# A change to a kernel

A Trainium2 kernel in raw Bass. Each change is traced through the code before it is run; then its result is given, and at the end why.

## The inputs

From the reference program:

~~~python
D_MODEL = 1024
BATCH = 1
SEQ = 256
DEPTH = 2
DEC_BATCH = 8
DEC_SEQ = 1
PAST_LEN = 1024
PAGE_SIZE = 128
HEAD_DIM = 64
D_MIX = D_MODEL
A_HEADS = 4
A_WIDTH = A_HEADS * HEAD_DIM
A_BRANCHES = ((128, 1), (512, 4), (2048, 16))
A_WIN = max(w for w, _ in A_BRANCHES)
B_HEADS = 8
B_KV_HEADS = 2
B_GROUP = B_HEADS // B_KV_HEADS
B_WIDTH = B_HEADS * HEAD_DIM
B_KV_WIDTH = B_KV_HEADS * HEAD_DIM
CMP_BLK = 32
SEL_BLK = 64
CMP_PER_SEL = SEL_BLK // CMP_BLK
N_SEL = 16
B_WIN = 512
FORCE_BONUS = 16.0
C_WIDTH = D_MIX - A_WIDTH - B_WIDTH
C_BLOCKS = 4
C_BLK = C_WIDTH // C_BLOCKS
CONV_W = 4
LRU_C = 8.0
D_FF = 2816
ALPHA = (2 * DEPTH) ** 0.25
BETA = (8 * DEPTH) ** -0.25
ROPE_THETA = 10000.0
Q_BLK = 128
EPS = 1e-5
SCALE = HEAD_DIM ** -0.5
IN_SPLITS = (A_WIDTH, A_WIDTH, A_WIDTH, B_WIDTH, B_KV_WIDTH, B_KV_WIDTH, B_KV_WIDTH, B_KV_WIDTH, B_KV_WIDTH, B_KV_WIDTH, 3 * B_HEADS, C_WIDTH, C_WIDTH)
IN_IS_VALUE = (0, 0, 1, 0, 0, 1, 0, 1, 0, 1, 0, 0, 0)
~~~

The reference program's inputs, by name, type and shape:

~~~text
x_prompt: float32 [1, 256, 1024]
x_sample: float32 [8, 1, 1024]
cache_a_kv: float32 [2, 8, 1024, 2, 4, 64]
cache_bc_kv: float32 [2, 80, 128, 2, 2, 64]
cache_bs_kv: float32 [2, 80, 128, 2, 2, 64]
cache_bw_kv: float32 [2, 8, 512, 2, 2, 64]
state_c_h: float32 [2, 8, 256]
state_c_conv: float32 [2, 8, 3, 256]
page_table: int32 [8, 8]
w_in: float32 [2, 1024, 2584]
b_gate: float32 [2, 24]
cmp_wk: float32 [2, 32, 64]
cmp_wv: float32 [2, 32, 64]
out_g_a: float32 [2, 256]
out_g_b: float32 [2, 512]
out_g_c: float32 [2, 256]
conv_w: float32 [2, 4, 256]
conv_b: float32 [2, 256]
lru_wr: float32 [2, 4, 64, 64]
lru_br: float32 [2, 256]
lru_wi: float32 [2, 4, 64, 64]
lru_bi: float32 [2, 256]
lru_lam: float32 [2, 256]
w_out: float32 [2, 1024, 1024]
ln_g: float32 [2, 3, 1024]
ln_b: float32 [2, 3, 1024]
ffn_wg: float32 [2, 2, 1024, 2816]
ffn_wu: float32 [2, 2, 1024, 2816]
ffn_wd: float32 [2, 2, 2816, 1024]
~~~

## The kernel

This version passes the check below. Parts that the changes do not touch are left out, as marked.

~~~python
from contextlib import ExitStack
import concourse.bass as bass
from concourse import mybir
P = 128
D_MODEL = 1024
SEQ = 256
DEPTH = 2
DEC = 8
PAST = 1024
PAGE = 128
PAGES = PAST // PAGE
HD = 64
D_FF = 2816
# ... lines 14 to 22 left out
TOK = SEQ + DEC
KC = D_MODEL // P
FC = D_FF // P
TT = SEQ // P
N_TOKEN_MAJOR = 2048
N_GATES = 24
C_COL = N_TOKEN_MAJOR + N_GATES
AQ, AK, AV, BQ, BC, BS, BW = 0, 256, 512, 768, 1280, 1536, 1792
SLOTS = 3
SLOT = 4096
GROUP = 256
FFN_GROUPS = D_FF // GROUP
FFN_USES = FFN_GROUPS + KC
MIX_USES = 5 + 2
LAYER_USES = 2 * FFN_USES + MIX_USES
assert LAYER_USES % SLOTS == 0
WIN_USE, WOUT_USE = FFN_USES, FFN_USES + 5
LOOPED = FFN_GROUPS // SLOTS
HALF = DEC // 2
RING = HALF
RING_W = PAGES * 256 + 4 * 256 + 2 * 512
# ... lines 44 to 53 left out
V_START = KC + DEPTH
V_LAYER = 2 + 12 + 1 + 3 + 5 + 1 + 1 + 2 * (2 * HALF + 3 + 3)
A_LAYER = 2 + 4 + 5 + 2 * (1 + 10) + 2 * 2 * HALF
# ... lines 57 to 75 left out
    def next(self, sem, by=1):
# ... lines 77 to 80 left out
def build(nc, x_prompt, x_sample, cache_a_kv, cache_bc_kv, cache_bs_kv, cache_bw_kv, state_c_h, state_c_conv,
# ... lines 82 to 87 left out
    with ctx:
# ... lines 89 to 92 left out
        def rounded(name, over, first, shape):
            return nc.alloc_sbuf_tensor_at(name, shape, F32R, offset=placed[over] + 4 * first)
        def sem(name):
            return ctx.enter_context(nc.semaphore(name))
        consts = sb("consts", [P, TABLE_COLS])
        weights = sb("weights", [P, SLOTS, SLOT])
        ring = sb("ring", [P, RING, RING_W])
# ... lines 100 to 106 left out
        gate_w = sb("gate_w", [P, KC, N_GATES])
# ... lines 108 to 114 left out
        shared = sb("shared", [P, 12560])
        at = [0]
        def carve(cols, reset=None):
# ... lines 118 to 128 left out
        feats = carve(10 * TOK).rearrange("p (c t) -> p c t", c=10)
# ... lines 130 to 165 left out
        samples = z_flat[0:DEC, 0:2048]
        def table_of(name, rows_=P):
            a, b = TABLE[name]
# ... lines 169 to 176 stand in the diff
            a = free_ring[0]
            free_ring[0] += cols
            assert free_ring[0] <= RING_W
            return ring[:, SLOTS, a:a + cols]
        carve_ring(KC * TOK)
# ... lines 182 to 188 stand in the diff
            return weights[:, k % SLOTS, half_of(k, half)]
# ... lines 190 to 196 stand in the diff
            return weights[:, k % SLOTS, :]
        def rows_of(t):
            if t < TT:
                return P, slice(t * P, (t + 1) * P), tokens[:, t, :]
            return DEC, slice(SEQ, TOK), samples
        banks = [ctx.enter_context(nc.psum_tensor(f"bank{i}", [P, 512], F32)) for i in range(8)]
        consts_in, table_in, x_in, rows_in, page_in = sem("consts_in"), sem("table_in"), sem("x_in"), sem("rows_in"), sem("page_in")
        small_in, gate_w_in, lru_w_in = sem("small_in"), sem("gate_w_in"), sem("lru_w_in")
        landed = [sem(f"landed{i}") for i in range(SLOTS)]
        ring_in = [sem(f"ring_in{i}") for i in range(RING)]
        ring_used = sem("ring_used")
        bc_in = [sem(f"bc_in{i}") for i in range(2)]
        bc_weighted, bc_used = sem("bc_weighted"), sem("bc_used")
        cleared, warm_ready, eps_ready = sem("cleared"), sem("warm_ready"), sem("eps_ready")
        v_full, v_free = sem("v_full"), sem("v_free")
        a_full, a_free = sem("a_full"), sem("a_free")
        s_full, s_free = sem("s_full"), sem("s_free")
        gate_full, up_full, silu_done, hidden_done = sem("gate_full"), sem("up_full"), sem("silu_done"), sem("hidden_done")
        y_full, z_done, sq_done, stat_done = sem("y_full"), sem("z_done"), sem("sq_done"), sem("stat_done")
        lam_ready, lam_exp, var_done, std_done, norm_done, x_ready = sem("lam_ready"), sem("lam_exp"), sem("var_done"), sem("std_done"), sem("norm_done"), sem("x_ready")
        tok_ready, gates_raw, gates_ready = sem("tok_ready"), sem("gates_raw"), sem("gates_ready")
        xc_ready, gate_r, lru_f, lru_s, gelu_ready, finals_ready = (
            sem("xc_ready"), sem("lru_gates"), sem("lru_f"), sem("lru_s"), sem("gelu_ready"), sem("finals_ready"))
        prod_ready, cmp_ready, masked, exps, probs_ready, pv_done = (
            sem("prod_ready"), sem("cmp_ready"), sem("masked"), sem("exps"), sem("probs_ready"), sem("pv_done"))
# ... lines 222 to 227 stand in the diff
        s_masked, s_exps, imp_ready, s_probs, s_pt, outs_ready, sub_done, mean_done = (
            sem("s_masked"), sem("s_exps"), sem("imp_ready"), sem("s_probs"), sem("s_pt"),
            sem("outs_ready"), sem("sub_done"), sem("mean_done"))
        rms_sq, rms_stat, rms_std, yn_ready = sem("rms_sq"), sem("rms_stat"), sem("rms_std"), sem("yn_ready")
        vec, act_own = sem("vector_step"), sem("scalar_step")
        stage_ready, rows_stored, states_stored, y_stored = (
            sem("stage_ready"), sem("rows_stored"), sem("states_stored"), sem("y_stored"))
        state_ready = sem("state_ready")
# ... lines 236 to 249 stand in the diff
            bc_count, ring_count = [0], [0]
            sp.dma_start(pt_sb[:, :], page_table.rearrange("b p -> (b p)").unsqueeze(0)).then_inc(page_in, 16)
            sp.dma_start(stage[:, 0:TT, :], x_prompt[0].rearrange("(t p) d -> p t d", p=P)).then_inc(x_in, 16)
# ... lines 253 to 272 stand in the diff
                for dst, src in parts:
                    sp.dma_start(dst, src).then_inc(landed[k % SLOTS], 16)
            def ffn_parts(l, j, k, col):
                dst = slot(k).rearrange("p (w c f) -> p w c f", w=2, c=KC)
                return [(dst[:, i, :, :], w[l, j].rearrange("(c p) f -> p c f", p=P)[:, :, col])
                        for i, w in enumerate((ffn_wg, ffn_wu))]
            def load_ring(l, b, parts=range(4)):
                s = b % RING
                for part in parts:
                    if part == 0:
                        ring_count[0] += 1
                        if ring_count[0] > RING:
                            sp.wait_ge(ring_used, ring_count[0] - RING)
                    if part < 2:
                        for p in range(part * 4, part * 4 + 4):
                            page = sp.value_load(pt_sb[0:1, b * PAGES + p:b * PAGES + p + 1], min_val=0, max_val=n_pool - 1)
                            sp.dma_start(ring[:, s, p * 256:(p + 1) * 256],
                                         cache_bs_kv[l, bass.ds(page, 1)].rearrange("o r a h d -> (o r) (a h d)"))\
                                .then_inc(ring_in[s], 16)
                    if part == 2:
                        sp.dma_start(ring[:, s, 2048:3072].rearrange("p (t n) -> p t n", t=4),
                                     cache_bw_kv[l, b].rearrange("(t p) a h d -> p t (a h d)", p=P)).then_inc(ring_in[s], 16)
                    if part == 3:
                        rows_a = cache_a_kv[l, b].rearrange("r a h d -> r (a h d)")
                        sp.dma_start(ring[:, s, 3072:3584], rows_a[PAST - P:PAST, :]).then_inc(ring_in[s], 16)
                        sp.dma_start(ring[0:96, s, 3584:4096],
                                     rows_a[512:896, :].rearrange("(p s) n -> p s n", s=4)[:, 0, :]).then_inc(ring_in[s], 16)
                        sp.dma_start(ring[96:P, s, 3584:4096],
                                     rows_a[0:512, :].rearrange("(p s) n -> p s n", s=16)[:, 0, :]).then_inc(ring_in[s], 16)
            def load_bc(l, b, part):
                n = bc_count[0]
                bc_count[0] += 1
                if n >= 2:
                    sp.wait_ge(bc_used, n - 1)
# ... lines 307 to 312 left out
            def ffn(l, j, base):
                for g in range(SLOTS):
                    load_slot(l, base + g, ffn_parts(l, j, base + g, slice(g * GROUP, (g + 1) * GROUP)))
                    if l + j + g == 0:
                        sp.dma_start(consts[:, 2 * P:], table[:, 2 * P:]).then_inc(table_in, 16)
                with sp.Fori(1, LOOPED) as i:
                    for s in range(SLOTS):
                        sp.wait_ge(up_full, (2 * l + j) * FC + 2 * (s - SLOTS + 1) + i * (2 * SLOTS))
                        for dst, src in ffn_parts(l, j, base + s, bass.ds(i * (SLOTS * GROUP) + s * GROUP, GROUP)):
                            sp.dma_start(dst, src).then_inc(landed[(base + s) % SLOTS], 16)
# ... lines 323 to 330 left out
            for l in range(DEPTH):
                ffn(l, 0, 0)
                w = w_in[l].rearrange("(c p) n -> p c n", p=P)
                def load_w_in(g):
                    col = slice((g - 1) * 512, g * 512) if g else slice(C_COL, C_COL + 512)
                    dst = slot(WIN_USE + g).rearrange("p (c n) -> p c n", c=KC)
                    load_slot(l, WIN_USE + g, [(dst[:, a:a + 4, :], w[:, a:a + 4, col]) for a in (0, 4)])
# ... lines 338 to 347 stand in the diff
                    sp.wait_ge(v_full, V_START + (l - 1) * V_LAYER + 15)
                sp.dma_start(gate_w[:, :, :], w[:, :, N_TOKEN_MAJOR:C_COL]).then_inc(gate_w_in, 16)
                load_w_in(1)
                load_w_in(2)
                load_pages(2, 5)
                load_w_in(3)
# ... lines 354 to 360 stand in the diff
                    col = slice(g * 512, (g + 1) * 512)
                    rows_b = wo[256:768, col].rearrange("(k g d) n -> k d g n", k=2, g=4)
                    load_slot(l, WOUT_USE + g, [
                        (dst[:, 0:2, :], wo[0:256, col].rearrange("(c p) n -> p c n", p=P)),
                        (dst[0:HD, 2:6, :], rows_b[0]), (dst[HD:P, 2:6, :], rows_b[1]),
                        (dst[:, 6:8, :], wo[768:1024, col].rearrange("(c p) n -> p c n", p=P))])
                for b in range(HALF, DEC):
                    load_ring(l, b)
                sp.wait_ge(mix_ready, l + 1)
                ffn(l, 1, WOUT_USE + 2)
        @block.gpsimd
        def _(pool):
# ... lines 373 to 394 left out
            for l in range(DEPTH):
# ... lines 396 to 400 left out
                pool.dma_start(gate_bias[:, l, :], b_gate[l].unsqueeze(0).to_broadcast([P, N_GATES])).then_inc(small_in, 16)
            def subtract_mean(n):
                pool.wait_ge(mean_done, n + 1)
                for c in pool_chunks(n):
                    nc.gpsimd.tensor_tensor(z[:, c, :], z[:, c, :], mean_sb[:, :], ALU.subtract).then_inc(sub_done, 1)
            for l in range(DEPTH):
# ... lines 407 to 421 left out
                for col, width, out_p, out_s in ((AK, 512, a_prompt, a_sample), (BC, 256, bc_prompt, bc_sample),
# ... lines 423 to 427 left out
                    pool.dma_start(dst, tokens[:, :, col:col + width]).then_inc(rows_stored, 16)
                    pool.dma_start(out_s[l, :, 0].rearrange("b a h d -> b (a h d)"),
                                   samples[:, col:col + width]).then_inc(rows_stored, 16)
                subtract_mean(3 * l + 1)
                subtract_mean(3 * l + 2)
            for half in range(2):
                col = slice(half * 512, (half + 1) * 512)
                pool.wait_ge(stage_ready, 3 * (half + 1))
                pool.dma_start(y_prompt[0].rearrange("(t p) d -> p t d", p=P)[:, :, col], stage[:, 0:TT, col]).then_inc(y_stored, 16)
                pool.dma_start(y_sample.rearrange("b s d -> (b s) d")[:, col], stage[0:DEC, TT, col]).then_inc(y_stored, 16)
            pool.wait_ge(rows_stored, 16 * 8 * DEPTH)
            pool.wait_ge(states_stored, 16 * 4 * DEPTH)
            pool.wait_ge(y_stored, 64)
        @block.tensor
        def _(pe):
# ... lines 443 to 458 left out
            mm = nc.tensor.matmul
# ... lines 460 to 463 left out
            for c in range(KC):
                out = bank_v()
                for t in range(3):
                    r, col, _ = rows_of(t)
                    last = nc.tensor.transpose(out[:, col], stage[0:r, t, c * P:(c + 1) * P], ident[0:r, 0:r])
                last.then_inc(v_full, 1)
            def turn_rows():
                pe.wait_ge(rows_in, 16 * 15 * DEPTH)
                for l in range(DEPTH):
                    out = bank_v()
                    nc.tensor.transpose(out[:, 0:72], rows[0:72, 2 * l, :], ident[0:72, 0:72])
                    nc.tensor.transpose(out[:, 128:192], rows[0:64, 2 * l + 1, :], ident[0:64, 0:64]).then_inc(v_full, 1)
            def wait_x(l, phase, c=KC - 1):
                pe.wait_ge(x_ready, KC * (3 * l + phase) + c + 1)
            def ffn(l, j, base):
                f = 2 * l + j
                pe.wait_ge(v_free, made.now("v tiles"))
                def group(k, done, n0):
                    for q in range(2):
                        if not isinstance(n0, int) or f or n0 + q >= 2:
                            pe.wait_ge(hidden_done, n0 + (f * FC + q - 1))
                        for i, full in ((0, gate_full), (1, up_full)):
                            if q == 0:
                                pe.wait_ge(low_done, done + (i + 1))
# ... lines 488 to 505 stand in the diff
                    pe.wait_ge(table_in, 16)
# ... lines 507 to 513 stand in the diff
                            if g == 0:
                                pe.wait_ge(hidden_ready, f * FC + c + 1)
                            last = product(out, wh[:, i, :], wl[:, i, :], hidden_high[:, c, :], hidden_low[:, c, :],
                                           c == 0, c == FC - 1)
                    return last
                residual(3 * l + 2 * j, down)
            def product(out, w_high, w_low, v_high, v_low, start, stop):
                mm(out, w_low, v_high, start=start, stop=False)
                mm(out, w_high, v_low, start=False, stop=False)
                return mm(out, w_high, v_high, start=False, stop=stop)
            def residual(n, y_chunk):
                def stats(g):
                    pe.wait_ge(sq_done, n * KC + g + 1)
                    mm(banks[6][:, 0:TOK], mean_w, z[:, g, :], start=(g == 0), stop=(g == KC - 1), skip_group_check=True)
                    mm(banks[7][:, 0:TOK], mean_w, ln_squares[:, g % 2, :], start=(g == 0), stop=(g == KC - 1),
                       skip_group_check=True).then_inc(stat_done, 1)
                for g in range(KC):
                    if g >= 2:
                        pe.wait_ge(z_done, n * KC + g - 1)
                    y_chunk(g, banks[4 + g % 2][:, 0:TOK]).then_inc(y_full, 1)
# ... lines 534 to 536 left out
            def mix(l):
                compressed = [0]
                def compress():
                    m = compressed[0]
                    compressed[0] += 1
                    b, half = m // 2, m % 2
                    pe.wait_ge(bc_weighted, l * 2 * DEC + m + 1)
                    for i in range(4):
                        page = half * 4 + i
                        row = (b % HALF) * CMP
                        last = part(banks[4][row:row + CMP, (b // HALF) * 256:(b // HALF + 1) * 256],
# ... lines 548 to 574 stand in the diff
                        pe.wait_ge(lru_w_in, 16 * 8 * (l + 1))
                        pe.wait_ge(xc_ready, l + 1)
                        for c in range(2):
                            for i in range(2):
                                out = bank_a()
                                mm(out[:, 0:TOK], lru_w[:, c * 2 + i, :], xc[:, c, :], start=True, stop=True)\
                                    .then_inc(a_full, 1)
                    if g == 2:
# ... lines 583 to 585 left out
                        nc.tensor.transpose(out[0:36, P:2 * P], finals[:, 1, :], ident).then_inc(v_full, 1)
                        compress()
                        pe.wait_ge(gate_w_in, 16 * (l + 1))
                        for t in range(3):
# ... lines 590 to 596 stand in the diff
                for n, col_t in enumerate((AQ, AQ + P, AK, AK + P, BQ, BQ + P, BQ + 2 * P, BQ + 3 * P, BS, BW)):
                    out = bank_v() if n % 2 else bank_a()
                    for t in range(3):
                        r, col, src = rows_of(t)
                        last = nc.tensor.transpose(out[:, col], src[:, col_t:col_t + P], ident[0:r, 0:r])
                    last.then_inc(v_full if n % 2 else a_full, 1)
                feats_tiles[:] = made.now(a_full), made.now("v tiles")
# ... lines 604 to 616 left out
                def project(g, out):
                    k = WOUT_USE + g // 4
                    if g % 4 == 0:
                        pe.wait_ge(landed[k % SLOTS], landed_value(l, k))
# ... lines 621 to 629 left out
            def prompt_start(l):
# ... lines 631 to 639 left out
                last.then_inc(v_full, 1)
# ... lines 641 to 644 left out
                last.then_inc(v_full, 1)
                pe.wait_ge(cmp_ready, l + 1)
            def prompt_block(l, qb, ua, ub):
# ... lines 648 to 661 left out
                    def turn(u):
# ... lines 663 to 669 left out
                        last.then_inc(a_full, 1)
# ... lines 671 to 777 left out
            def sample_values(l, hf):
# ... lines 779 to 791 left out
                nc.tensor.transpose(out[0:DEC, 2 * RA:3 * RA], own_p[0:RA, 16:24], ida).then_inc(v_full, 1)
                pe.wait_ge(s_pt, n + 1)
                out_b, out_a = bank_v(), bank_v()
                for b in range(HALF):
                    rows8, cols = slice(b * 8, b * 8 + 8), slice(b * P, (b + 1) * P)
# ... lines 797 to 814 left out
                for b in range(HALF):
                    cols = slice(b * P, (b + 1) * P)
# ... lines 817 to 820 left out
                last.then_inc(v_full, 1)
# ... lines 822 to 825 left out
            for half in range(2):
                wait_x(DEPTH, 0, half * 4 + 3)
                for t in range(3):
                    r, col, _ = rows_of(t)
# ... lines 830 to 832 left out
                    last.then_inc(v_full, 1)
        @block.scalar
        def _(act):
            made = Tally()
            go = nc.scalar.activation
            act.wait_ge(warm_ready, 1)
            def bank_a():
                n = made.next(a_full)
                act.wait_ge(a_full, n)
# ... lines 842 to 847 left out
            def split_high(k, value):
                act.wait_ge(landed[k % SLOTS], value)
                for half in range(2):
                    go(high(k, half), raw(k, half), ACT.Copy).then_inc(high_done, 1)
            def square_chunks(n, ahead):
                go(warm[:, :], warm[:, :], ACT.Sqrt)
                for g in range(KC):
                    ahead(g)
                    act.wait_ge(z_done, n * KC + g + 1)
                    if n * KC + g >= 2:
                        act.wait_ge(stat_done, n * KC + g - 1)
                    go(ln_squares[:, g % 2, :], z[:, g, :], ACT.Square).then_inc(sq_done, 1)
                norm(n)
            def norm(n):
                l, i = n // 3, n % 3
                act.wait_ge(var_done, n + 1)
                go(rstd[:, 0, :], rstd[:, 0, :], ACT.Sqrt).then_inc(std_done, 1)
                for c in range(KC):
                    act.wait_ge(norm_done, n * KC + c + 1)
# ... lines 867 to 874 stand in the diff
                f = 2 * l + j
                base = j * (WOUT_USE + 2)
                if f == 0:
                    split_high(0, landed_value(0, 0))
                def group(g, i=None):
                    k = base + g + 1
                    for q in range(2):
                        if q == 0:
                            value = landed_value(l, k)
                            act.wait_ge(landed[k % SLOTS], value if i is None else i * 32 + value)
                        go(high(k, q), raw(k, q), ACT.Copy).then_inc(high_done, 1)
                        n = f * FC + 2 * g + q
                        act.wait_ge(gate_full, n + 1 if i is None else i * (2 * SLOTS) + (n + 1))
                        if i is not None or n >= 2:
                            act.wait_ge(hidden_ready, n - 1 if i is None else i * (2 * SLOTS) + (n - 1))
                        go(silu[:, q, :], banks[2 * q][:, 0:TOK], ACT.Silu).then_inc(silu_done, 1)
                for g in range(SLOTS):
                    group(g)
                with act.Fori(1, LOOPED) as i:
                    for g in range(SLOTS):
                        group(g, i)
                for g in range(LOOPED * SLOTS, FFN_GROUPS):
                    group(g)
                if f == 0:
                    act.wait_ge(lam_ready, 1)
                    go(rstd[:, 0, 0:4], rstd[:, 0, 0:4], ACT.Exp).then_inc(lam_exp, 1)
# ... lines 901 to 913 stand in the diff
                        go(dst[:, c, :], ps[:, 0:TOK], ACT.Sigmoid,
                           bias=params[:, l, 66 + 2 * i + c:67 + 2 * i + c]).then_inc(a_free, 1)
                act.wait_ge(a_free, made.now(a_full))
                for c in range(2):
# ... lines 918 to 931 stand in the diff
                prompt_block(l, 0, 0, 10)
                prompt_block(l, 1, 0, SPLIT)
# ... lines 934 to 941 left out
                for c in range(KC):
                    if c >= 2:
                        act.wait_ge(rms_stat, l * KC + c - 1)
                    go(squares[:, c % 2, :], mixed[:, c, :], ACT.Square).then_inc(rms_sq, 1)
# ... lines 946 to 950 left out
                def ahead(g):
                    if g == 1:
                        act.wait_ge(ring_used, 2 * HALF * (l + 1))
                        split_high(WOUT_USE + 2, landed_value(l, WOUT_USE + 2))
                square_chunks(3 * l + 1, ahead)
            def prompt_block(l, qb, ua, ub):
                nk = (qb + 1) * P
                done = (2 * l + qb) * 10
                if ua == 0:
                    act.wait_ge(masked, done + (2 * l + qb) + 1)
                    go(pc[:, :], pc[:, :], ACT.Exp).then_inc(exps, 1)
# ... lines 962 to 969 left out
                def evac(u):
# ... lines 971 to 974 left out
                    go(probs_t[:, (done + u) % 2, 0:n], ps[:, 0:n], ACT.Copy).then_inc(a_free, 1)
                exp_unit(ua)
                if ua == 0:
# ... lines 978 to 980 left out
                    go(pc_t[0:HD, :], ps[0:HD, 0:P], ACT.Copy).then_inc(a_free, 1)
# ... lines 982 to 985 left out
            def sample_scores(l, hf):
# ... lines 987 to 992 left out
                for b in range(HALF):
                    for i in (1, 3):
# ... lines 995 to 998 left out
                        go(key_t[:, m % 4, :], ps[:, :], ACT.Copy).then_inc(a_free, 1)
# ... lines 1000 to 1007 left out
        def _(dve):
            made = Tally()
            ttr = nc.vector.tensor_tensor_reduce
            tt, ts, stt, copy = nc.vector.tensor_tensor, nc.vector.tensor_scalar, nc.vector.scalar_tensor_tensor, nc.vector.tensor_copy
            reduce = nc.vector.tensor_reduce
            def bank_v(full=v_full, value=None):
                n = made.next("v tiles")
                dve.wait_ge(full, made.next(v_full) if value is None else value)
# ... lines 1016 to 1029 left out
            def low_x(c):
                tt(x_low[:, c, :], x[:, c, :], x_high[:, c, :].bitcast(F32), ALU.subtract).then_inc(low_x_ready, 1)
            for c in range(KC):
                ps = bank_v()
                copy(x[:, c, :], ps[:, 0:TOK])
                free_v(copy(x_high[:, c, :], ps[:, 0:TOK]))
                if c:
                    dve.wait_ge(v_free, c)
                    low_x(c - 1)
# ... lines 1039 to 1048 stand in the diff
                for l in range(DEPTH):
                    ps = bank_v()
                    copy(params[:, l, :], ps[:, 0:72])
# ... lines 1052 to 1057 left out
                tt(e, lam, s1, ALU.min).then_inc(lam_ready, 1)
# ... lines 1059 to 1071 left out
            def residual(n, factor, ahead):
                for g in range(KC):
                    ahead(g)
                    dve.wait_ge(y_full, n * KC + g + 1)
                    stt(z[:, g, :], banks[4 + g % 2][:, 0:TOK], factor, x[:, g, :], ALU.mult, ALU.add).then_inc(z_done, 1)
                dve.wait_ge(stat_done, (n + 1) * KC)
# ... lines 1078 to 1081 left out
                step(tt(v, banks[7][:, 0:TOK], rstd[:, 1, :], ALU.subtract))
                ts(v, v, 0.0, EPS / ALPHA ** 2, ALU.max, ALU.add).then_inc(var_done, 1)
                dve.wait_ge(std_done, n + 1)
                step(nc.vector.reciprocal(v, v))
                for c in range(KC):
                    if c in pool_chunks(n):
                        dve.wait_ge(sub_done, pool_chunks_to(n, c))
# ... lines 1089 to 1110 stand in the diff
                            value = i * (2 * SLOTS) + value
                            n_th = bass.ds(i * (2 * SLOTS) + n, 1)
                        else:
                            n_th = slice(n, n + 1)
                        h, both = silu[:, q, :], silu[:, q:q + 1, :]
                        dve.wait_ge(silu_done, value)
                        dve.wait_ge(up_full, value)
                        tt(h, h, banks[2 * q + 1][:, 0:TOK], ALU.mult).then_inc(hidden_done, 1)
                        dve.wait_ge(hidden_done, value)
                        copy(hidden_high[:, n_th, :], both).then_inc(hidden_high_done, 1)
                        dve.wait_ge(hidden_high_done, value)
                        tt(hidden_low[:, n_th, :], both, hidden_high[:, n_th, :].bitcast(F32), ALU.subtract)\
                            .then_inc(hidden_ready, 1)
# ... lines 1124 to 1126 left out
                for g in range(SLOTS):
                    group(g)
                with dve.Fori(1, LOOPED) as i:
                    for g in range(SLOTS):
                        group(g, i)
                for g in range(LOOPED * SLOTS, FFN_GROUPS):
                    group(g)
                if f == 0:
# ... lines 1135 to 1143 stand in the diff
                sin = table_of("sin", r)[:, t * HD:(t + 1) * HD].unsqueeze(1)
                src = ps[0:r, col:col + heads * HD].rearrange("p (h d) -> p h d", h=heads)
                t1 = rope_t[0:r, 0, 0:heads * HD].rearrange("p (h d) -> p h d", h=heads)
                t2 = rope_t[0:r, 1, 0:heads * HD].rearrange("p (h d) -> p h d", h=heads)
                hf = HD // 2
                tt(t1, src, cos.to_broadcast([r, heads, HD]), ALU.mult)
                tt(t2[:, :, 0:hf], src[:, :, hf:HD], sin[:, :, 0:hf].to_broadcast([r, heads, hf]), ALU.mult)
                step(tt(t2[:, :, hf:HD], src[:, :, 0:hf], sin[:, :, hf:HD].to_broadcast([r, heads, hf]), ALU.mult))
                return tt(dst, t1, t2, ALU.add)
            def mix(l):
                par = params[:, l, :]
                if l == 0:
                    dve.wait_ge(small_in, 16 * 17 * DEPTH)
                    dve.wait_ge(table_in, 16)
                weighted = [0]
                def weight():
                    k = l * 2 * DEC + weighted[0]
                    weighted[0] += 1
# ... lines 1162 to 1167 stand in the diff
                    copy(conv_x[:, c, 3:259], ps[:, 0:SEQ])
                    copy(conv_s[:, c, :, 0:3], states[:, l, c * 24:c * 24 + 24].rearrange("p (b j) -> p b j", b=DEC))
                    free_v(copy(conv_s[:, c, :, 3], ps[:, SEQ:TOK]))
# ... lines 1171 to 1173 left out
                for c in range(2):
                    for j in range(4):
                        wj = par[:, 56 + 2 * j + c:57 + 2 * j + c]
                        for dst, src in ((xc[:, c, 0:SEQ], conv_x[:, c, j:j + SEQ]), (xc[:, c, SEQ:TOK], conv_s[:, c, :, j])):
                            if j == 0:
                                mark(ts(dst, src, wj, par[:, 64 + c:65 + c], ALU.mult, ALU.add))
                            else:
                                mark(stt(dst, src, wj, dst, ALU.mult, ALU.add))
                        settle()
                dve.sem_inc(xc_ready, 1)
# ... lines 1184 to 1189 stand in the diff
                        bq = tok[:, BQ:BQ + 512].rearrange("p (g k d) -> p g k d", g=4, k=2)
                        if g == 0:
                            last = rope(ps, 0, 8, heads(AQ, 8), t, r)
                        elif g == 1:
                            rope(ps, 256, 4, bq[:, :, 0, :], t, r)
                            last = copy(tok[:, AV:AV + 256], ps[0:r, 0:256])
                        elif g == 2:
# ... lines 1197 to 1234 left out
                    if g == 2:
# ... lines 1236 to 1240 left out
                        for t in range(3):
                            r, _, _ = rows_of(t)
                            ps = bank_v()
                            free_v(tt(gates[0:r, t, :], ps[0:r, 0:N_GATES], gate_bias[0:r, l, :], ALU.add))
# ... lines 1245 to 1250 stand in the diff
                prompt_start(l)
                sample_scores(l, 0)
# ... lines 1253 to 1265 left out
                    stt(mixed[:, c, :], mixed[:, c, :], par[:, 48 + c:49 + c], rstd[:, g, :], ALU.mult, ALU.mult)\
                        .then_inc(yn_ready, 1)
# ... lines 1268 to 1274 stand in the diff
                n_s[0] += 1
                dve.wait_ge(s_full, n_s[0])
                return banks[5 + (n_s[0] - 1) % 3]
            def prompt_start(l):
                settle()
                for t in range(TT):
                    mark(tt(prod_c[:, t, 0:256], tokens[:, t, BC:BC + 256], cmp_w[:, l, :], ALU.mult))
# ... lines 1282 to 1291 left out
                dve.wait_ge(a_full, l * A_LAYER + 11)
# ... lines 1293 to 1299 left out
            def prompt_block(l, qb, ua, ub):
# ... lines 1301 to 1306 left out
                    if ua == 0:
                        for k in range(2):
                            ps = bank_s()
                            stt(pc[:, :].rearrange("p (g k n) -> p g k n", g=4, k=2)[:, :, k, :],
                                ps[:, 0:32].rearrange("p (g n) -> p g n", g=4), SCALE, vis_add[:, 0:4, :],
                                ALU.mult, ALU.add).then_inc(s_free, 1)
                        dve.wait_ge(s_free, n_s[0])
                        step(reduce(mx, p3, AX_X, ALU.max))
                        tt(p3, p3, mx.unsqueeze(2).to_broadcast([P, 8, 8]), ALU.subtract).then_inc(masked, 1)
# ... lines 1316 to 1322 left out
                    def norm_unit(u):
# ... lines 1324 to 1330 left out
                        tt(pr, pr, st[:, 4:6].unsqueeze(2).to_broadcast([P, 2, nk]), ALU.mult).then_inc(probs_ready, 1)
# ... lines 1332 to 1358 left out
            def sample_scores(l, hf):
# ... lines 1360 to 1364 left out
                for k in range(2):
                    half = slice(k * HD, (k + 1) * HD)
# ... lines 1367 to 1429 left out
            def sample_values(l, hf):
# ... lines 1431 to 1465 left out
                for k in range(2):
                    half = slice(k * HD, (k + 1) * HD)
# ... lines 1468 to 1490 left out
def shape_table():
# ... lines 1492 to 1506 left out
    half = HD // 2
# ... lines 1508 to 1554 left out
~~~

## The check

Each version is built for the chip and then run in the instruction-level simulator with its race detector on. The run must end, and the outputs must be finite and agree with the reference within bounds. A version can fail by a data race, a semaphore race, a deadlock, NaN or inf, wrong values, a read of memory that it has not written, or a refusal by the build. The simulator fills memory that was never written with NaN and refuses most reads of bytes that still belong to an earlier tile. The race detector takes semaphore waits and drains, with what follows from them, as order. Queue order serves between TensorE's matmuls and transposes, except in the row-tile case below; on another engine it does not order a compute instruction's write after an earlier compute instruction's read, whatever the distance. It also counts as data races, when nothing orders them, two engines on one PSUM bank and 32-partition quadrant, reads included; two matmuls from different row tiles of one tiling mode into one bank and quadrant; and two Pool instructions in which different Q7 cores both read or both write the same 16 partitions, the cores being counted from each operand's start partition. A wait on an engine's compute instruction covers its earlier compute instructions. Most reads of SBUF or PSUM bytes last written under another tensor's name are refused, padding included.

## Change 1, to the kernel above

~~~diff
--- before.py
+++ after.py
@@ -169,8 +169,10 @@
             return consts[0:rows_, a:b]
         assert RING_W == SLOT and SLOTS < RING
         x_high = rounded("x_high", "z", 0, [P, KC, TOK])
+        mix_x_high = rounded("mix_x_high", "shared", TT * 2048 + 2 * TOK, [P, KC, TOK])
+        mix_x_low = rounded("mix_x_low", "x", 0, [P, KC, TOK])
         x_low = rounded("x_low", "ring", SLOTS * RING_W, [P, KC, TOK])
-        w_high = rounded("w_high", "ring", 0, [P, SLOTS, SLOT])
+        w_high = rounded("w_high", "ring", 0, [P, RING, SLOT])
         w_low = rounded("w_low", "weights", 0, [P, SLOTS, SLOT])
         free_ring = [0]
         def carve_ring(cols):
@@ -182,7 +184,7 @@
         ln_squares = carve_ring(2 * TOK).rearrange("p (c t) -> p c t", c=2)
         rows = carve_ring(2 * DEPTH * P).rearrange("p (l n) -> p l n", l=2 * DEPTH)
         def half_of(k, half):
-            down = (k % (WOUT_USE + 2)) >= FFN_GROUPS
+            down = (k % (WOUT_USE + 2)) >= FFN_GROUPS and not WIN_USE <= k < WOUT_USE
             n = (FC * P if down else SLOT) // 2
             return slice(half * n, (half + 1) * n)
         def raw(k, half):
@@ -190,7 +192,8 @@
         def low(k, half):
             return w_low[:, k % SLOTS, half_of(k, half)]
         def high(k, half):
-            return w_high[:, k % SLOTS, half_of(k, half)]
+            place = 2 + (k - WIN_USE) % 2 if WIN_USE <= k < WOUT_USE else k % SLOTS
+            return w_high[:, place, half_of(k, half)]
         ident = table_of("ident")
         mean_w = table_of("mean")
         def slot(k):
@@ -222,6 +225,7 @@
         mix_ready = sem("mix_ready")
         high_done, low_done, low_x_ready, high_x_ready = (
             sem("high_done"), sem("low_done"), sem("low_x_ready"), sem("high_x_ready"))
+        x_restored = sem("x_restored")
         hidden_high_done, hidden_ready = sem("hidden_high_done"), sem("hidden_ready")
         q_ready, cmp_full, cmp_out = sem("q_ready"), sem("cmp_full"), sem("cmp_out")
         kt_used, scores_read = sem("kt_used"), sem("scores_read")
@@ -236,14 +240,28 @@
         landed_at, landed_layer = landed_counts()
         def landed_value(l, k):
             return l * landed_layer[k % SLOTS] + landed_at[k]
-        def halves_before(l, j, u):
-            return 2 * ((2 * l + j) * FFN_USES + u)
-        def feeds_ffn(n):
-            return n % 3 != 0 and n < 3 * DEPTH - 1
+        def halves_before(l, k):
+            return 2 * (l * (LAYER_USES - 2) + (k if k < WOUT_USE else k - 2))
+        def split_x(n):
+            return n < 3 * DEPTH - 1
         def pool_chunks(n):
-            return [c for c in range(KC) if feeds_ffn(n) or c % 3]
+            return [c for c in range(KC) if split_x(n) or c % 3]
         def pool_chunks_to(n, c):
             return sum(len(pool_chunks(m)) for m in range(n)) + len([i for i in pool_chunks(n) if i <= c])
+        def used(l, k):
+            if k < 0:
+                l, k = l - 1, k + LAYER_USES
+            if k == WIN_USE:
+                return a_full, l * A_LAYER + 2
+            if k <= WIN_USE + 4 and k > WIN_USE:
+                return v_full, V_START + l * V_LAYER + (5, 8, 11, 18)[k - WIN_USE - 1]
+            if k in (WOUT_USE, WOUT_USE + 1):
+                return y_full, (3 * l + 1) * KC + 4 * (k - WOUT_USE + 1)
+            j = k > WOUT_USE
+            g = k - (WOUT_USE + 2) * j
+            if g < FFN_GROUPS:
+                return up_full, (2 * l + j) * FC + 2 * (g + 1)
+            return y_full, (3 * l + 2 * j) * KC + g - FFN_GROUPS + 1
         block = ctx.enter_context(nc.Block())
         @block.sync
         def _(sp):
@@ -253,20 +271,6 @@
             sp.dma_start(stage[0:DEC, TT, :], x_sample.rearrange("b s d -> (b s) d")).then_inc(x_in, 16)
             sp.dma_start(consts[:, 0:2 * P], table[:, 0:2 * P]).then_inc(consts_in, 16)
             sp.wait_ge(page_in, 16)
-            def used(l, k):
-                if k < 0:
-                    l, k = l - 1, k + LAYER_USES
-                if k == WIN_USE:
-                    return a_full, l * A_LAYER + 2
-                if k <= WIN_USE + 4 and k > WIN_USE:
-                    return v_full, V_START + l * V_LAYER + (5, 8, 11, 18)[k - WIN_USE - 1]
-                if k in (WOUT_USE, WOUT_USE + 1):
-                    return y_full, (3 * l + 1) * KC + 4 * (k - WOUT_USE + 1)
-                j = k > WOUT_USE
-                g = k - (WOUT_USE + 2) * j
-                if g < FFN_GROUPS:
-                    return up_full, (2 * l + j) * FC + 2 * (g + 1)
-                return y_full, (3 * l + 2 * j) * KC + g - FFN_GROUPS + 1
             def load_slot(l, k, parts):
                 if l * LAYER_USES + k >= SLOTS:
                     sp.wait_ge(*used(l, k - SLOTS))
@@ -338,10 +342,12 @@
                 def load_pages(a, b):
                     for m in range(a, b):
                         load_bc(l, m // 2, m % 2)
-                        if m >= 2:
-                            if m == 2 + 4 * SLOTS:
-                                sp.wait_ge(stat_done, (3 * l + 1) * KC)
+                        if 2 <= m < 10:
                             load_ring(l, (m - 2) // 4, [(m - 2) % 4])
+                        if m == 13:
+                            sp.wait_ge(*used(l, WIN_USE + 3))
+                        if m >= 13:
+                            load_ring(l, 3, [m - 13])
                 load_pages(0, 2)
                 load_w_in(0)
                 if l:
@@ -354,7 +360,9 @@
                 load_pages(5, 8)
                 load_w_in(4)
                 load_pages(8, 2 * DEC)
-                load_ring(l, HALF - 1, (2, 3))
+                load_ring(l, 3, [3])
+                sp.wait_ge(*used(l, WIN_USE + 4))
+                load_ring(l, 2)
                 wo = w_out[l]
                 for g in range(2):
                     dst = slot(WOUT_USE + g).rearrange("p (c n) -> p c n", c=KC)
@@ -488,18 +496,18 @@
                             wh, wl = (w(k, i).rearrange("p (c f) -> p c f", c=KC) for w in (high, low))
                             for c in range(KC):
                                 if isinstance(n0, int) and n0 + q + i == 0:
-                                    pe.wait_ge(low_x_ready, f * KC + c + 1)
+                                    pe.wait_ge(low_x_ready, (3 * l + 2 * j) * KC + c + 1)
                                 last = product(banks[2 * q + i][:, 0:TOK], wh[:, c, q * P:(q + 1) * P],
                                                wl[:, c, q * P:(q + 1) * P], x_high[:, c, :], x_low[:, c, :],
                                                c == 0, c == KC - 1)
                             last.then_inc(full, 1)
                 for g in range(SLOTS):
-                    group(base + g, halves_before(l, j, g), 2 * g)
+                    group(base + g, halves_before(l, base + g), 2 * g)
                 with pe.Fori(1, LOOPED) as i:
                     for s in range(SLOTS):
-                        group(base + s, i * (2 * SLOTS) + halves_before(l, j, s), i * (2 * SLOTS) + 2 * s)
+                        group(base + s, i * (2 * SLOTS) + halves_before(l, base + s), i * (2 * SLOTS) + 2 * s)
                 for g in range(LOOPED * SLOTS, FFN_GROUPS):
-                    group(base + g, halves_before(l, j, g), 2 * g)
+                    group(base + g, halves_before(l, base + g), 2 * g)
                 if f == 0:
                     pe.wait_ge(hidden_done, FC)
                     turn_rows()
@@ -507,7 +515,7 @@
                 def down(g, out):
                     k = base + FFN_GROUPS + g
                     for half in range(2):
-                        pe.wait_ge(low_done, halves_before(l, j, FFN_GROUPS + g) + half + 1)
+                        pe.wait_ge(low_done, halves_before(l, k) + half + 1)
                         wh, wl = (w(k, half).rearrange("p (c d) -> p c d", d=P) for w in (high, low))
                         for i in range(FC // 2):
                             c = half * (FC // 2) + i
@@ -548,27 +556,30 @@
                                     table_of("selw")[:, 28 - 4 * page:60 - 4 * page], bc_pages[:, m % 2, i, :],
                                     start=(page == 0), stop=(page == 7))
                     last.then_inc(bc_used, 1)
+                def parts_of(k, c, cols):
+                    half, i = c // 4, c % 4
+                    if i == 0:
+                        pe.wait_ge(low_done, halves_before(l, k) + half + 1)
+                    return (w(k, half).rearrange("p (c n) -> p c n", c=4)[:, i, cols] for w in (high, low))
                 k = WIN_USE
-                w = slot(k).rearrange("p (c n) -> p c n", c=KC)
-                pe.wait_ge(landed[k % SLOTS], landed_value(l, k))
                 for m in range(4):
                     out = bank_v() if m < 2 else bank_a()
                     for c in range(KC):
                         if m == 0:
-                            wait_x(l, 1, c)
-                        last = mm(out[:, 0:TOK], w[:, c, m * P:(m + 1) * P], x[:, c, :], start=(c == 0), stop=(c == KC - 1))
+                            pe.wait_ge(low_x_ready, (3 * l + 1) * KC + c + 1)
+                        last = product(out[:, 0:TOK], *parts_of(k, c, slice(m * P, (m + 1) * P)),
+                                       mix_x_high[:, c, :], mix_x_low[:, c, :], c == 0, c == KC - 1)
                     last.then_inc(v_full if m < 2 else a_full, 1)
                     if m >= 2:
                         compress()
                 for g in range(4):
                     k = WIN_USE + 1 + g
-                    w = slot(k).rearrange("p (c n) -> p c n", c=KC)
-                    pe.wait_ge(landed[k % SLOTS], landed_value(l, k))
                     for t in range(3):
                         r, col, _ = rows_of(t)
                         out = bank_v()
                         for c in range(KC):
-                            last = mm(out[0:r, :], x[:, c, col], w[:, c, :], start=(c == 0), stop=(c == KC - 1))
+                            last = product(out[0:r, :], mix_x_high[:, c, col], mix_x_low[:, c, col],
+                                           *parts_of(k, c, slice(0, 512)), c == 0, c == KC - 1)
                         last.then_inc(v_full, 1)
                         compress()
                     if g == 0:
@@ -590,7 +601,8 @@
                             r, col, _ = rows_of(t)
                             out = bank_v()
                             for c in range(KC):
-                                last = mm(out[0:r, 0:N_GATES], x[:, c, col], gate_w[:, c, :], start=(c == 0), stop=(c == KC - 1))
+                                mm(out[0:r, 0:N_GATES], mix_x_high[:, c, col].bitcast(F32), gate_w[:, c, :], start=(c == 0), stop=False)
+                                last = mm(out[0:r, 0:N_GATES], mix_x_low[:, c, col].bitcast(F32), gate_w[:, c, :], start=False, stop=(c == KC - 1))
                             last.then_inc(v_full, 1)
                         compress()
                 pe.wait_ge(tok_ready, 12 * (l + 1))
@@ -867,8 +879,8 @@
                     affine = dict(bias=params[:, l, 24 + i * 8 + c:25 + i * 8 + c],
                                   scale=params[:, l, i * 8 + c:i * 8 + c + 1])
                     go(x[:, c, :], z[:, c, :], ACT.Identity, **affine).then_inc(x_ready, 1)
-                    if feeds_ffn(n):
-                        go(x_high[:, c, :], z[:, c, :], ACT.Identity, **affine).then_inc(high_x_ready, 1)
+                    if split_x(n):
+                        go((x_high if i else mix_x_high)[:, c, :], z[:, c, :], ACT.Identity, **affine).then_inc(high_x_ready, 1)
                 if i != 0 and n < 3 * DEPTH - 1:
                     go(warm[:, :], warm[:, :], ACT.Silu)
             def ffn(l, j):
@@ -901,13 +913,21 @@
                 def ahead(g):
                     if g < KC - 1:
                         split_high(base + FFN_GROUPS + g + 1, landed_value(l, base + FFN_GROUPS + g + 1))
-                    elif j and l < DEPTH - 1:
+                    elif not j:
+                        split_high(WIN_USE, landed_value(l, WIN_USE))
+                    elif l < DEPTH - 1:
                         split_high(0, landed_value(l + 1, 0))
                 square_chunks(3 * l + 2 * j, ahead)
             def mix(l):
+                def split_w_in(g):
+                    if g >= 2:
+                        act.wait_ge(*used(l, WIN_USE + g - 2))
+                    split_high(WIN_USE + g, landed_value(l, WIN_USE + g))
+                split_w_in(1)
                 for c in range(2):
                     ps = bank_a()
                     go(gelu[:, c, :], ps[:, 0:TOK], ACT.Gelu_apprx_tanh).then_inc(a_free, 1)
+                split_w_in(2)
                 for c in range(2):
                     for i, dst in enumerate((lru_r, lru_i)):
                         ps = bank_a()
@@ -918,14 +938,18 @@
                     go(lru_t[:, c, :], lru_r[:, c, :], ACT.Tanh, scale=decay[:, l, c:c + 1]).then_inc(gate_r, 1)
                 for c in range(2):
                     go(rstd[:, c, :], lru_r[:, c, :], ACT.Exp, scale=decay[:, l, c:c + 1]).then_inc(gate_r, 1)
+                split_w_in(3)
                 act.wait_ge(lru_f, l + 1)
                 for c in range(2):
                     go(lru_t[:, c, :], lru_t[:, c, :], ACT.Sqrt, scale=-1.0).then_inc(lru_s, 1)
+                split_w_in(4)
                 act.wait_ge(gates_raw, l + 1)
                 for t in range(3):
                     r, _, _ = rows_of(t)
                     go(gates[0:r, t, :], gates[0:r, t, :], ACT.Sigmoid).then_inc(gates_ready, 1)
                 for n in range(0, 10, 2):
+                    if n == 2:
+                        act.wait_ge(x_restored, l + 1)
                     ps = bank_a()
                     go(feats[:, n, :], ps[:, 0:TOK], ACT.Copy).then_inc(a_free, 1)
                 sample_scores(l, 0)
@@ -1039,10 +1063,9 @@
             v_read()
             low_x(KC - 1)
             dve.sem_inc(x_ready, KC)
-            def split_low(l, j, u, halves=(0, 1), i=None):
-                k = j * (WOUT_USE + 2) + u
+            def split_low(l, k, halves=(0, 1), i=None):
                 for half in halves:
-                    value = halves_before(l, j, u) + half + 1
+                    value = halves_before(l, k) + half + 1
                     dve.wait_ge(high_done, value if i is None else i * (2 * SLOTS) + value)
                     tt(low(k, half), raw(k, half), high(k, half).bitcast(F32), ALU.subtract).then_inc(low_done, 1)
             def columns():
@@ -1089,22 +1112,25 @@
                     else:
                         step(tt(z[:, c, :], z[:, c, :], mean_sb[:, :], ALU.subtract))
                     tt(z[:, c, :], z[:, c, :], v, ALU.mult).then_inc(norm_done, 1)
-                    if feeds_ffn(n) and c >= 2:
+                    if split_x(n) and c >= 2:
                         low_of_norm(n, c - 2)
-                if feeds_ffn(n):
+                if split_x(n):
                     low_of_norm(n, KC - 2)
                     low_of_norm(n, KC - 1)
             def low_of_norm(n, c):
-                m = (2 * (n // 3) + n % 3 // 2) * KC + c + 1
-                dve.wait_ge(high_x_ready, m)
-                low_x(c)
+                dve.wait_ge(high_x_ready, n * KC + c + 1)
+                if n % 3:
+                    low_x(c)
+                else:
+                    tt(mix_x_low[:, c, :], x[:, c, :], mix_x_high[:, c, :].bitcast(F32), ALU.subtract).then_inc(low_x_ready, 1)
             def ffn(l, j):
                 f = 2 * l + j
+                base = j * (WOUT_USE + 2)
                 if f == 0:
-                    split_low(0, 0, 0)
+                    split_low(0, 0)
                 def group(g, i=None):
                     for q in range(2):
-                        split_low(l, j, g + 1, (q,), i)
+                        split_low(l, base + g + 1, (q,), i)
                         n = 2 * g + q
                         value = f * FC + n + 1
                         if i is not None:
@@ -1135,9 +1161,11 @@
                     columns()
                 def ahead(g):
                     if g < KC - 1:
-                        split_low(l, j, FFN_GROUPS + g + 1)
-                    elif j and l < DEPTH - 1:
-                        split_low(l + 1, 0, 0)
+                        split_low(l, base + FFN_GROUPS + g + 1)
+                    elif not j:
+                        split_low(l, WIN_USE)
+                    elif l < DEPTH - 1:
+                        split_low(l + 1, 0)
                 residual(3 * l + 2 * j, 0.5 / ALPHA, ahead)
             def rope(ps, col, heads, dst, t, r):
                 cos = table_of("cos", r)[:, t * HD:(t + 1) * HD].unsqueeze(1)
@@ -1162,6 +1190,7 @@
                     dve.wait_ge(bc_in[k % 2], 64 * (k // 2 + 1))
                     pages = bc_pages[:, k % 2, :, :]
                     tt(pages, pages, cmp_w[:, l, :].unsqueeze(1).to_broadcast([P, 4, 256]), ALU.mult).then_inc(bc_weighted, 1)
+                split_low(l, WIN_USE + 1)
                 mark(nc.vector.memset(conv_x[:, :, 0:3], 0.0))
                 for c in range(2):
                     ps = bank_v()
@@ -1184,6 +1213,8 @@
                 for g in range(4):
                     for t in range(3):
                         r, _, tok = rows_of(t)
+                        if t and g < 3:
+                            split_low(l, WIN_USE + 2 + g, (t - 1,))
                         weight()
                         ps = bank_v()
                         heads = lambda a, n: tok[:, a:a + n * HD].rearrange("p (h d) -> p h d", h=n)
@@ -1245,6 +1276,8 @@
                         weight()
                         v_read()
                         dve.sem_inc(gates_raw, 1)
+                tt(x[:, :, :], mix_x_high[:, :, :].bitcast(F32), mix_x_low[:, :, :].bitcast(F32), ALU.add).then_inc(x_restored, 1)
+                dve.wait_ge(x_restored, l + 1)
                 for n in range(1, 10, 2):
                     ps = bank_v()
                     free_v(copy(feats[:, n, :], ps[:, 0:TOK]))
@@ -1268,7 +1301,7 @@
                 dve.wait_ge(rows_stored, 16 * 8 * (l + 1))
                 def ahead(g):
                     if g == 1:
-                        split_low(l, 1, 0)
+                        split_low(l, WOUT_USE + 2)
                 residual(3 * l + 1, 1.0 / ALPHA, ahead)
             n_s = [0]
             def bank_s():
~~~

### Trace

1. The diff in order.
 - Aliases: `mix_x_high` in "shared" at column TT*2048+2*TOK = 4624, `mix_x_low` over "x"; `w_high` grows from 3 to RING = 4 slots.
 - `half_of`, `high`: uses 19..23 split at 2048 columns; their high parts go to places 2 and 3.
 - `x_restored` is new; `halves_before` takes (l, k); `split_x` replaces `feeds_ffn`; `used` moves up.
 - SP: ring loads reordered to 0, 1, 3, 2, with waits on `used`.
 - PE: `product` for w_in, gates as two fp32 matmuls, low waits renumbered.
 - ACT: `mix_x_high`, `split_w_in`, an `x_restored` wait before feats 2.
 - DVE: `split_low` for w_in, low parts for the mix, x rebuilt before feats.

2. Half counts. FFN_USES = 11+8 = 19, so WIN is 19..23, WOUT 24 and 25, the second FFN 26..44, LAYER_USES = 45. Halves split per layer are 2*(19+5+19) = 86, and `halves_before` adds 2*43 = 86. Use 19 gives 38, use 26 gives 2*24 = 48, right after use 23's second half (48). ACT order is 0..18, 19 at `ahead(7)`, 20..23 in the mix, 26 at the mix residual's `ahead(1)`; DVE matches, with 21, 22 and 23 split one half at each of t = 1 and 2. The counts agree.

3. x counts. `high_x_ready` rises by 8 for n = 0..4, and the wait is n*KC+c+1. `low_x_ready` starts with 8 from the input, then 8 per n. The mix waits (3l+1)*8+c+1, met by n = 3l; the second FFN of layer 0 waits 16+c+1, met by n = 1; layer 1's first waits 24+c+1, met by n = 2. `pool_chunks` and `pool_chunks_to` share `split_x`, so `sub_done` stays consistent.

4. Does use 19's high part overwrite a place PE still reads? Place 2 was last held by use 17 (17%3 = 2), down chunk 6. At `ahead(7)` ACT has passed `z_done` for chunk 6, which follows `y_full` for it. The reads are over.

5. Place 3 holds `x_low`, `ln_squares` and `rows`. Use 20 is split at the start of the mix, after `norm(3l)` waited `var_done`. DVE signalled that after all `stat_done`, so PE is past the squares, the FFN reads of `x_low` and, in layer 0, `turn_rows`. `x_low` is rewritten only at n = 3l+1. No conflict.

6. Reuse of places 2 and 3: use 21 waits `used(19)` (a_full 2), use 22 waits `used(20)` (v_full 2+3 = 5), use 23 waits `used(21)` (8). DVE's reads of the high parts precede `low_done`, on which PE waited. Use 22's v_full 11 and use 23's 18 fit the tiles: 11+1+3 = 15, then 3 more.

7. Ring loads. At m = 2, `load_bc` waits `bc_used` for the first compress, which follows all down products, so slots 0 and 1 are free. At m = 13, `bc_used` 12 means compress 11, after g = 2; `used(22)` then frees slot 3. Slot 2 waits for `used(23)`. In layer 1, b = 3 has ring count 11 and waits only `ring_used` 7, while slot 3's last reader is the eighth. Can that race? ACT waited `ring_used` 8 before use 26, and the layer-1 loads come after PE work fed by that chain. It is ordered.

8. Deadlock. DVE at mix start needs high 20: ACT needs only its landing, and SP loads it after `used(17)`. DVE at g = 0, t = 1 needs high 21: ACT has two gelus first, whose tiles need only use 19 and the early weightings. The twelve weightings of the g loop plus those at g = 2 (compress 11 and the gates) leave two for the unprinted lines at 1162 to 1167, which PE's compresses 0 and 1 require. High 22 follows the LRU gates, which PE issues after g = 0. High 23 follows `lru_f`, and DVE asks for it at g = 2, t = 1. Is `lru_f` raised before that? Its line is left out (1197 to 1234, before `if g == 2:`); PE needs finals straight after g = 2's products. The printed lines show no cycle.

9. SP side of the same question: use 19 must land before ACT can square chunk 7. `load_slot` waits `used(16)`, y_full of chunk 5, which precedes. `load_pages(0, 2)` comes first; the printed part of `load_bc` waits only `bc_used`, and the rest (307 to 312) is left out. Printed lines close no loop.

10. `mix_x_low` is written over x by an elementwise instruction that reads x[c] at the same addresses. ACT's x write precedes its high write, and DVE waits for the latter. PE's old `wait_x(l, 1, c)` reads of x are gone, gates included. Each read uses the name last written.

11. Rebuilding x: DVE writes x after `bank_v` for g = 3, t = 2, so v_full 18 shows that PE has completed every read of `mix_x_low`. DVE then waits on its own `x_restored` before feats. The residual later reads x under x, written in this layer. High plus low loses only the rounding of the low part.

12. Is `mix_x_high` overwritten by feats chunk 0, which ACT writes without a wait? `feats` is 10*TOK wide; if it follows the token tile at 2*2048 = 4096, chunk 2 starts at 4096+528 = 4624, exactly the alias, and chunks 2..9 are its 2112 columns. ACT waits before n = 2; DVE's chunk 3 follows its own wait. Chunks 0 and 1 lie outside. The carve lines are left out, as are any other carves there, so this rests on the matching offset.

13. On the way in, columns 4624..6736 may hold hidden data from the FFN. ACT writes after `var_done`, which follows PE's down products and DVE's hidden reads. Samples in z come later: DVE waited `high_x_ready`, so ACT's reads of z are done.

14. Legality. `product` takes float32r on both sides with at most 512 output columns; gates use fp32 on both sides through `bitcast(F32)`, one start at c = 0 and one stop at the last low product. The Trainium skill's page on PSUM says a first matmul clears the bits of its bank and quadrants; each tile here is one group begun once, so accumulation is right. `parts_of` waits at i = 0, before the matmul is emitted. Pool still touches only SBUF, and its subtracts on z use the existing form. No new allocation takes space.

15. Weight slots: `low` overwrites `raw` after `high_done`, and SP reloads after `used`. Use 22 reloads slot 1 after use 19's products, use 24 slot 0 after use 21. WOUT is read raw after a fresh DMA.

16. Weighing: no fault follows from the printed lines. The riskiest access is `mix_x_high` on the feats columns, closed by `act.wait_ge(x_restored, l + 1)` at n = 2 and DVE's wait on the same semaphore. The residual doubt lies in the unprinted carves and the place of `lru_f`. The forecast is that the version passes.

Verdict before the run: it passes the check (chance of passing: 75 in 100).

### Result

The version passed the check.

## Why change 1 passed

A near version read memory that it had not written, or went out of bounds:

~~~text
RuntimeError: Attempt to read data for sbuf tensor shared (id: 24) accessed memory that's potentially conflicting with
  - mix_x_high_52 (line 94, 
~~~

From that version to this one:

~~~diff
--- before.py
+++ after.py
@@ -171,5 +171,4 @@
         x_high = rounded("x_high", "z", 0, [P, KC, TOK])
         mix_x_high = rounded("mix_x_high", "shared", TT * 2048 + 2 * TOK, [P, KC, TOK])
-        mix_x_high_f32 = feats[:, 2:10, :]
         mix_x_low = rounded("mix_x_low", "x", 0, [P, KC, TOK])
         x_low = rounded("x_low", "ring", SLOTS * RING_W, [P, KC, TOK])
@@ -603,6 +602,6 @@
                             out = bank_v()
                             for c in range(KC):
-                                mm(out[0:r, 0:N_GATES], mix_x_high_f32[:, c, col], gate_w[:, c, :], start=(c == 0), stop=False)
-                                last = mm(out[0:r, 0:N_GATES], x[:, c, col], gate_w[:, c, :], start=False, stop=(c == KC - 1))
+                                mm(out[0:r, 0:N_GATES], mix_x_high[:, c, col].bitcast(F32), gate_w[:, c, :], start=(c == 0), stop=False)
+                                last = mm(out[0:r, 0:N_GATES], mix_x_low[:, c, col].bitcast(F32), gate_w[:, c, :], start=False, stop=(c == KC - 1))
                             last.then_inc(v_full, 1)
                         compress()
@@ -1124,5 +1123,5 @@
                     low_x(c)
                 else:
-                    tt(mix_x_low[:, c, :], x[:, c, :], mix_x_high_f32[:, c, :], ALU.subtract).then_inc(low_x_ready, 1)
+                    tt(mix_x_low[:, c, :], x[:, c, :], mix_x_high[:, c, :].bitcast(F32), ALU.subtract).then_inc(low_x_ready, 1)
             def ffn(l, j):
                 f = 2 * l + j
@@ -1278,5 +1277,5 @@
                         v_read()
                         dve.sem_inc(gates_raw, 1)
-                tt(x[:, :, :], mix_x_high_f32, x[:, :, :], ALU.add).then_inc(x_restored, 1)
+                tt(x[:, :, :], mix_x_high[:, :, :].bitcast(F32), mix_x_low[:, :, :].bitcast(F32), ALU.add).then_inc(x_restored, 1)
                 dve.wait_ge(x_restored, l + 1)
                 for n in range(1, 10, 2):
~~~

The deciding rule comes from the check: most reads of SBUF or PSUM bytes last written under another tensor's name are refused. `mix_x_high` lies at column 4096 + 528 = 4624 of `shared` and holds 8 × 264 = 2112 columns. The near version's `mix_x_high_f32 = feats[:, 2:10, :]` names the same bytes through `shared`. ACT had written them as `mix_x_high`, so a read through `feats` is refused, as the message says: a read for `shared` conflicting with `mix_x_high_52`. The message does not name the instruction. The first such read in the flow is likely DVE's subtract in `low_of_norm`.

The passing version reads `mix_x_high[:, c, :].bitcast(F32)`, which changes the dtype and keeps the name. Its gates and restore also read `mix_x_low` instead of `x`. Those near-version reads of `x` would likely meet the same rule; not run.

After that, `feats` may reuse the bytes. ACT waits `act.wait_ge(x_restored, l + 1)` before chunk 2. DVE raises `x_restored` after tile 18 of the layer's `v_full` count, hence after PE's reads, and rewrites `x` under its own name. The near version's refusal concerns names: the bytes are the same ones, so it shows no harm on a chip.

The trace in hindsight. The forecast was right. Steps 10 to 12 decided it: names, the rebuilt `x`, and the ordered reuse of the `feats` columns. Step 10 states the name rule only in a closing line on `mix_x_low`; step 14 cites `bitcast(F32)` for legality alone, so the naming risk on `mix_x_high` was closed briefly. Recounted: 86 halves per layer, 38 and 48 for uses 19 and 26, 2112 columns. Two details are false, and neither changes the forecast. Step 5 says that `x_low` is rewritten only at n = 3l+1, but `low_of_norm` calls `low_x` wherever `n % 3` is not 0, so it is also rewritten at n = 2. Step 8 places two weightings in unprinted lines 1162 to 1167, but those lines stand in the diff and call no `weight()`; the two must be in left-out lines, likely 1171 to 1173. Steps 8 and 9 rested on left-out lines (`lru_f`, part of `load_bc`), step 12 on the left-out carve, step 13 on a guessed hidden layout. The near version's `feats[:, 2:10, :]` supports step 12's offset, and the pass settles the cycle doubt in the simulator.

To carry over. When a change lays a second tensor over existing bytes, check for every read, including those that only want another dtype, that it goes through the name that last wrote them, and that the bytes a read through the old name covers are rewritten under that name before it.
